# A change to a kernel

A Trainium2 kernel in raw Bass. Each change is traced through the code before it is run; then its result is given, and at the end why.

## The inputs

From the reference program:

~~~python
D_MODEL = 1024
BATCH = 1
SEQ = 1024
DEPTH = 2
GRID_W = 64
EPS = 1e-6
A_HEADS = 8
A_HEAD_DIM = D_MODEL // 16
A_WIDTH = A_HEADS * A_HEAD_DIM
CONV_WIDTH = 3
B_GROUPS = 4
B_GROUP_DIM = D_MODEL // 8
B_WIDTH = B_GROUPS * B_GROUP_DIM
EVEN_IN = 4 * A_WIDTH + 2 * B_WIDTH
EVEN_MIX = A_WIDTH + B_WIDTH
HEAD_DIM = 128
N_HEADS = D_MODEL // HEAD_DIM
N_KV_HEADS = N_HEADS // 4
Q_WIDTH = N_HEADS * HEAD_DIM
KV_WIDTH = N_KV_HEADS * HEAD_DIM
ODD_IN = 2 * Q_WIDTH + 2 * KV_WIDTH
ROPE_THETA = 10000.0
Q_BLOCK = 128
N_EVEN = (DEPTH + 1) // 2
N_ODD = DEPTH // 2
DEPTH_2 = 1
D_MIX = 2 * D_MODEL
D_POOL = D_MIX // 2
D_MLSTM = D_MIX - D_POOL
POOL_WINDOWS = (2, 4, 8, 16)
N_POOL_GROUPS = len(POOL_WINDOWS)
POOL_GROUP_DIM = D_POOL // N_POOL_GROUPS
N_HEADS_2 = 4
HEAD_DIM_2 = D_MLSTM // N_HEADS_2
QKV_BLOCK = 4
N_QKV_BLOCKS = D_MLSTM // QKV_BLOCK
CONV_WIDTH_2 = 5
CHUNK = 128
N_DIRS = 2
NEG_INF = -1e30
_drawn_inputs = setup_inputs
def setup_inputs(seed=0):
    out = dict(first_inputs(seed))
    for name, value in second_inputs(seed + 1).items():
        if name != "x":
            out[name + "_2"] = value
    return out
def setup_inputs(seed=0):
    import zlib
    import numpy as np
    out = dict(_drawn_inputs(seed))
    spreads = {}
    factors = {'norm_odd': 8.0, 'q_gain': 8.0, 'k_gain': 8.0, 'conv_b_2': 4.996}
    for name, (base, spread) in spreads.items():
        noise = np.random.default_rng([zlib.crc32(name.encode()), seed]).standard_normal(out[name].shape)
        drawn = base * np.exp(spread * noise) if base else spread * noise
        out[name] = __import__('jax').numpy.asarray(drawn.astype(out[name].dtype))
    for name, factor in factors.items():
        out[name] = (out[name] * factor).astype(out[name].dtype)
    return out
~~~

## The kernel

This version passes the check below. Parts that the changes do not touch are left out, as marked.

~~~python
from contextlib import ExitStack
import numpy as np
import concourse.bass as bass
from concourse import mybir
P = 128
S = 1024
D = 1024
KT = D // P
HALF = 512
EPS = 1e-6
F32 = mybir.dt.float32
F32R = mybir.dt.float32r
# ... lines 13 to 17 left out
HEADS, KV_HEADS = 8, 2
GROUP = HEADS // KV_HEADS
QT = S // P
# ... lines 21 to 31 left out
BASE = np.cumsum([0, EVEN_IN, EVEN_OUT, ODD_IN, ODD_OUT, SEC_IN, SEC_OUT]).tolist()
# ... lines 33 to 46 left out
    def link(instruction, semaphore=None):
# ... lines 48 to 55 left out
def build(nc, x_t, weight_units, channel_params, ident_in, dft_d, dft_s, rope, edge, block_mask,
          qkv_blocks, gate_w, gate_b, pool_w, reset_mask, out):
    ctx = ExitStack()
    with ctx:
        def sem(name):
            return ctx.enter_context(nc.semaphore(name))
# ... lines 62 to 92 left out
        w_hi = keep("w_hi", [P, 2, KT * P], F32R)
        w_lo = keep("w_lo", [P, 2, KT * P], F32R)
# ... lines 95 to 100 left out
        opb_hi = keep("opb_hi", [P, KT, S], F32R)
        opb_lo = keep("opb_lo", [P, KT, S], F32R)
# ... lines 103 to 127 left out
        pt_b_lo = nc.alloc_sbuf_tensor_at("pt_b_lo", [P, QT, 2 * P], F32R, offset=at[0])
        v_all = keep("v_all", [P, KV_HEADS, 2, QT, P], F32R)
        v_hi, v_lo = v_all[:, :, 0, :, :], v_all[:, :, 1, :, :]
        pt_hi = keep("pt_hi", [P, QT, 2 * P], F32R)
        pt_lo = keep("pt_lo", [P, QT, 2 * P], F32R)
# ... lines 133 to 140 left out
        pt_b_hi = nc.alloc_sbuf_tensor_at("pt_b_hi", [P, QT, 2 * P], F32R, offset=at[0])
        k_all = keep("k_all", [P, KV_HEADS, 2, S], F32R)
# ... lines 143 to 231 left out
        pair = [ctx.enter_context(nc.psum_tensor(f"pair{i}", [P, S], F32)) for i in range(2)]
        aux = ctx.enter_context(nc.psum_tensor("aux", [P, 4 * HALF], F32))
# ... lines 234 to 238 left out
        w_split = sem("w_split")
# ... lines 240 to 243 left out
        unit_done = sem("unit_done")
        pair_free = [sem(f"pair_free{i}") for i in range(2)]
# ... lines 246 to 262 left out
        q_scaled, z_scaled = sem("q_scaled"), sem("z_scaled")
        raw_ready = sem("raw_ready")
        qhi_ready, q_ready = sem("qhi_ready"), sem("q_ready")
        bg_done, bg_free = sem("bg_done"), sem("bg_free")
        vt_ready, vtr_done, vhi_ready, v_ready = sem("vt_ready"), sem("vtr_done"), sem("vhi_ready"), sem("v_ready")
        szq_ready, s_done, neg_ready, exp_done = sem("szq_ready"), sem("s_done"), sem("neg_ready"), sem("exp_done")
        p_ready, t_done, pt_hi_ready, pt_ready = sem("p_ready"), sem("t_done"), sem("pt_hi_ready"), sem("pt_ready")
        pv_done, yq_done = sem("pv_done"), sem("yq_done")
# ... lines 271 to 286 left out
        ab_done = sem("ab_done")
        cq_ready, gr_loaded = sem("cq_ready"), [sem(f"gr_loaded{i}") for i in range(2)]
        kw_ready, upd_done, state_ready, acp_ready, h_done = (
            sem("kw_ready"), sem("upd_done"), sem("state_ready"), sem("acp_ready"), sem("h_done"))
        ht_read = sem("ht_read")
        bn_ready, rh_ready, ln_done, ht_done = sem("bn_ready"), sem("rh_ready"), sem("ln_done"), sem("ht_done")
        bd_made, m_done, shift_ready, skip_ready = (
            sem("bd_made"), sem("m_done"), sem("shift_ready"), sem("skip_ready"))
        mz_in = [sem(f"mz_in{i}") for i in range(2)]
        out_made, out_stored = sem("out_made"), [sem(f"out_stored{i}") for i in range(2)]
        def last_unit(job):
            return job if job < BASE[5] else BASE[5] + Y3_UNITS.index((job - BASE[5], 1))
        def wait_job(eng, job):
            eng.wait_ge(unit_done, last_unit(job) + 1)
        OP0 = {"even": 0, "y1": KT, "odd": 2 * KT, "y2": 3 * KT, "in": 4 * KT, "y3": 5 * KT}
        UNIT0 = {"even": BASE[0], "y1": BASE[1], "odd": BASE[2], "y2": BASE[3], "in": BASE[4], "y3": BASE[5]}
        Y0 = {"y1": 0, "y2": KT, "y3": 2 * KT}
        Y_DRAM = {"y1": y1_dram, "y2": y2_dram, "y3": y3_dram}
        THROUGH = {"y1": KT - 2, "y2": KT - 1, "y3": 2 * KT - 2}
        STORED = {"y1": (0, 0), "y2": (3, 3), "y3": (7, 6)}
        def stored(layer, n):
            return 16 * (STORED[layer][n % 2] + n // 2 + 1)
        def back(layer, k):
            before = {"y1": 0, "y2": int(k < THROUGH["y1"]),
                      "y3": int(k % KT < THROUGH["y1"]) + int(k % KT < THROUGH["y2"])}[layer]
            return 16 * (before + k // KT + 1)
        def out_buffer(h):
            return out_e if h < LAST else out_last
# ... lines 315 to 329 stand in the diff
            if h >= 1 or n in (0, 2):
                return aux[:, 0:S]
            return pair[0][:, :] if n == 5 else aux[:, S:2 * S]
        PREP_FROM = 1
        SCORES_AT = {7: (0, 8)}
        WEIGH_AT = (8, 9)
        LAST = MH - 1
        DECAY_AT = [{3: (0, 3), 4: (3, 6), 5: (6, 8), 6: (8, 11), 7: (11, 14), 8: (14, 16)}] + \
            [{1: (0, 4), 2: (4, 8), 3: (8, 12), 4: (12, 16)}] * LAST
        SPREAD = {(0, 0): (0,), (0, 1): (1, 2), (0, 2): (3, 4), (0, 3): (5, 6), (0, 4): (7,)}
        OWN = {(1, 10): (3,), (1, 11): (4,), (1, 13): (2,), (1, 14): (5,),
               (0, 0): (1,), (0, 1): (6,), (0, 2): (0,), (0, 3): (7,)}
        AT_END = {(1, 9): (4,), (1, 10): (3,), (1, 11): (5,)}
        STATS_AT = [SPREAD] * (LAST - 1) + [OWN, AT_END]
        FACTOR_AT = [5] * LAST + [4]
        SHIFT_AT = [6] * LAST + [5]
        LN_AT = [{6: (0, 1), 7: (2, 3, 4), 8: (5, 6), 9: (7,)}] * LAST + \
            [{6: (0, 1), 7: (2, 3), 8: (4, 5), 9: (6, 7)}]
        SKIP_AT = [(10, 12)] * LAST + [(10, 11)]
        TURN_AT = [(11, 14)] * LAST + [(11, 13)]
        GAIN_AT = [(12, 15)] * LAST + [(12, 14)]
        EARLY_HI = {0: 0, 1: 1, 12: 2, 13: 3}
        def sums_before(h, n, d):
            return NDIR * CH * h + NDIR * n + d
        ROWS_AT = 2
        block = ctx.enter_context(nc.Block())
        @block.sync
        def _(sp):
            loaded = [0]
            def weights_to(n):
                for u in range(loaded[0], min(n, UNITS)):
                    if u >= 3:
                        sp.wait_ge(w_split, u - 2)
# ... lines 363 to 382 left out
            for k in range(4, KT):
                sp.dma_start(xa[:, k, :], x_t[k]).then_inc(x_loaded[k], 16)
            weights_to(3)
            sp.dma_start(ident[:, :], ident_in).then_inc(consts, 16)
            sp.dma_start(tab_d[:, :, :], dft_d).then_inc(tables_in, 16)
            sp.dma_start(tab_s[:, :, :, :], dft_s).then_inc(tables_in, 16)
            for j in range(AB):
                weights_to(6 * j + 9)
                store_y("y1", 2 * j, y_a)
                store_y("y1", 2 * j + 1, y_a)
                if j == 2:
                    sp.wait_ge(rstd_ready, 1)
                    for k in range(THROUGH["y1"]):
                        sp.wait_ge(y_stored[k % 2], stored("y1", k))
                        sp.dma_start(y1_in[k], y1_dram[k]).then_inc(y_in[k], 16)
            weights_to(BASE[2] + 3)
            for k in range(KT):
                sp.wait_ge(x_done, k + 1)
                sp.dma_start(x1_dram[k], xa[:, k, :]).then_inc(x_stored, 16)
            sp.wait_ge(unit_done, BASE[2])
            sp.dma_start(rope_sb[:, :, :], rope).then_inc(rope_in, 16)
            for h in range(HEADS):
                weights_to(min(BASE[2] + 11 + 2 * h, BASE[3] + 3))
                store_y("y2", h, y_b)
                if h == HEADS - 2:
                    sp.wait_ge(unit_done, BASE[3])
                    for k in range(THROUGH["y2"]):
                        load_y("y2", k, opb_raw, KT)
# ... lines 411 to 417 stand in the diff
            sp.dma_start(blocks_d[:, :, :, :], qkv_blocks[1]).then_inc(consts_d, 16)
            sp.dma_start(bmask_d[:, :], block_mask).then_inc(consts_d, 16)
            sp.dma_start(gw_sb[:, :, :], gate_w).then_inc(consts_d, 16)
            sp.dma_start(gb_sb[:, :], gate_b).then_inc(consts_d, 16)
            sp.dma_start(edge_sb[:, :, :, :], edge).then_inc(consts_d, 16)
            for k in range(KT):
                weights_to(BASE[3] + 5 + k)
                sp.wait_ge(x_done, KT + k + 1)
                sp.dma_start(x2_dram[k], xc[:, k, :]).then_inc(x_stored, 16)
            sp.wait_ge(rstd_ready, 4)
            sp.dma_start(r_dram, rstd_c[:, :]).then_inc(r_stored, 16)
            for g in range(2):
                sp.dma_start(pw_sb[:, g, :, :], pool_w[g]).then_inc(pw_loaded[g], 16)
            for g in range(4):
                weights_to(BASE[4] + 15 + 4 * g)
                store_y("y3", 2 * g, y_d)
                store_y("y3", 2 * g + 1, y_d)
                if g + 2 < 4:
                    sp.dma_start(pw_sb[:, g % 2, :, :], pool_w[g + 2]).then_inc(pw_loaded[g % 2], 16)
                if g == 2:
                    sp.wait_ge(gate_ready, 1)
                    sp.dma_start(gate_dram[:, :], gate_rows[:, :]).then_inc(gate_stored, 16)
            def load_bm(h):
                if h >= 1:
                    sp.wait_ge(wt_made, NDIR * h)
                for d in range(NDIR):
                    sp.dma_start(bm_b[:, d, :], bm_dram[MH * d + h:MH * d + h + 1, :]
                                 .broadcast_to([P, S])).then_inc(bm_loaded, 16)
# ... lines 446 to 457 left out
            for t in range(KT):
# ... lines 459 to 461 left out
                if t == ROWS_AT:
# ... lines 463 to 468 left out
                    for d in range(NDIR):
                        for n, row in enumerate((a_row, t_row, f_row, b_row)):
# ... lines 471 to 487 left out
            sp.wait_ge(unit_done, BASE[5])
            sp.wait_ge(mz_stored[0], 16 * KT // 2)
            sp.wait_ge(mz_stored[1], 16 * KT // 2)
            def load_rows(h, half):
                if h >= 1:
                    sp.wait_ge(cq_ready, NDIR * ((CH - 1) * (h - 1) + (CH // 2 - 1 if half == 0 else CH - 1)))
                for d in range(NDIR):
                    cols = slice(0, HALF) if half == d else slice(HALF, S)
# ... lines 496 to 536 left out
            for k in range(KT):
                if k < 6:
                    sp.wait_ge(op_ready, OP0["y3"] + KT + k + 1)
                elif k == 6:
# ... lines 541 to 545 left out
            for half in range(2):
                cols = slice(half * HALF, (half + 1) * HALF)
# ... lines 548 to 553 left out
        def _(pool):
            def split(u):
                pool.wait_ge(w_loaded[u % 3], 16 * (u // 3 + 1))
                if u >= 2:
                    pool.wait_ge(unit_done, u - 1)
                    pool.wait_ge(w_split, u - 1)
                pool.tensor_copy(w_hi[:, u % 2, :], w_raw[:, u % 3, :]).then_inc(w_hi_done, 1)
                pool.wait_ge(w_hi_done, u + 1)
                pool.tensor_tensor(w_lo[:, u % 2, :], w_raw[:, u % 3, :], w_hi[:, u % 2, :],
                                   ALU.subtract).then_inc(w_split, 1)
            def split_begin(u):
                pool.wait_ge(w_first[u], 16)
                pool.tensor_copy(w_hi[:, u, 0:HALF], w_raw[:, u, 0:HALF]).then_inc(w_half, 1)
                pool.wait_ge(w_half, 2 * u + 1)
                pool.tensor_tensor(w_lo[:, u, 0:HALF], w_raw[:, u, 0:HALF], w_hi[:, u, 0:HALF],
                                   ALU.subtract).then_inc(w_half, 1)
            def split_rest(u):
                pool.wait_ge(w_loaded[u], 16)
                pool.tensor_copy(w_hi[:, u, HALF:S], w_raw[:, u, HALF:S]).then_inc(w_hi_done, 1)
                pool.wait_ge(w_hi_done, u + 1)
                pool.tensor_tensor(w_lo[:, u, HALF:S], w_raw[:, u, HALF:S], w_hi[:, u, HALF:S],
                                   ALU.subtract).then_inc(w_split, 1)
# ... lines 576 to 590 left out
            def scaled(h, n, d):
                c = n if d == 0 else CH - 1 - n
                cols = slice(c * P, (c + 1) * P)
# ... lines 594 to 598 left out
                elif h >= 1:
# ... lines 600 to 616 left out
        def _(pe):
            def unit(u, job, hi, lo, layer, kt0=0, wait_operand=False, first=True, last=True, slots=None, read=None):
                pe.wait_ge(w_split, u + 1)
                if first and job >= 2:
                    pe.wait_ge(pair_free[bank(job)], job // 2)
# ... lines 622 to 627 left out
                mm.then_inc(unit_done, 1)
            def unit_tile(u, job, hi, lo, k, kt0=0, first=True, last=True, slots=None):
                acc = pair[bank(job)]
                khi = slots[kt0 + k] if slots else kt0 + k
                wh = w_hi[:, u % 2, k * P:(k + 1) * P]
                wl = w_lo[:, u % 2, k * P:(k + 1) * P]
                for n, (w, x, kx) in enumerate(((wh, hi, khi), (wh, lo, kt0 + k), (wl, hi, khi))):
                    for half in range(2):
                        cols = slice(half * HALF, (half + 1) * HALF)
# ... lines 637 to 640 left out
            def high_products(u, k, hi, slot, acc=None, first=True):
                acc = pair[bank(u)] if acc is None else acc
                for w in (w_hi, w_lo):
                    for half in range(2):
                        cols = slice(half * HALF, (half + 1) * HALF)
                        pe.matmul(acc[:, cols], w[:, u % 2, k * P:(k + 1) * P], hi[:, slot, cols],
                                  start=(first and k == 0 and w is w_hi), stop=False)
            def low_products(u, k, lo, last, acc=None, kt0=0):
                acc = pair[bank(u)] if acc is None else acc
                for half in range(2):
                    cols = slice(half * HALF, (half + 1) * HALF)
                    mm = pe.matmul(acc[:, cols], w_hi[:, u % 2, k * P:(k + 1) * P], lo[:, kt0 + k, cols],
                                   start=False, stop=(last and k == KT - 1))
                return mm
            def first_pair(u, layer, hi, lo, slots=tuple(range(KT)), last=True, free=None, between=None, begun=0,
                           acc=None):
                pe.wait_ge(w_split, u + 1)
                pe.wait_ge(pair_free[bank(u)], u // 2)
# ... lines 659 to 661 left out
                pe.wait_ge(w_split, u + 2)
                pe.wait_ge(pair_free[bank(u + 1)], (u + 1) // 2)
# ... lines 664 to 670 left out
                mm.then_inc(unit_done, 1)
# ... lines 672 to 677 left out
                mm.then_inc(unit_done, 1)
            def norm_stats(n, acc, o):
                pe.wait_ge(acc_ready, (KT - 1) * (n + 1))
                for half in range(2):
                    cols = slice(half * HALF, (half + 1) * HALF)
                    mm = pe.matmul(o[:, cols], ones[:, :], acc[:, cols], start=True, stop=True)
                mm.then_inc(stat_done, 1)
            def half_products(u, job, half, hi, lo, kt0, first, last, between=None):
                cols = slice(half * HALF, (half + 1) * HALF)
                for k in range(KT):
                    wh = w_hi[:, u % 2, k * P:(k + 1) * P]
                    wl = w_lo[:, u % 2, k * P:(k + 1) * P]
                    slot = HI_SLOT[kt0 + k]
                    for n, (w, x) in enumerate(((wh, hi[:, slot, cols]), (wh, lo[:, kt0 + k, cols]),
                                                (wl, hi[:, slot, cols]))):
                        mm = pe.matmul(pair[bank(job)][:, cols], w, x, start=(first and k == 0 and n == 0),
# ... lines 694 to 697 left out
            def half_stats(half, acc, last, o):
                cols = slice(half * HALF, (half + 1) * HALF)
# ... lines 700 to 702 left out
            def last_pair(u, job, hi, lo):
                pe.wait_ge(w_split, u + 1)
                pe.wait_ge(pair_free[bank(job)], job // 2)
                half_products(u, job, 0, hi, lo, 0, True, False)
                pe.wait_ge(w_split, u + 2)
# ... lines 708 to 717 left out
            for half in range(2):
                cols = slice(half * HALF, (half + 1) * HALF)
# ... lines 720 to 723 left out
                for n, (w, x) in enumerate(((w_hi, op_hi), (w_hi, op_lo), (w_lo, op_hi))):
                    pe.matmul(pair[0][:, cols], w[:, 0, 0:P], x[:, 0, cols], start=(n == 0), stop=False)
            for k in range(1, KT + LAG):
                if k < KT:
                    if k == KT // 2:
                        pe.wait_ge(w_split, 1)
                    pe.wait_ge(op_ready, k + 1)
                    mm = unit_tile(0, 0, op_hi, op_lo, k)
                    if k == KT - 1:
                        mm.then_inc(unit_done, 1)
                if k >= LAG:
                    if k == LAG:
                        pe.wait_ge(w_half, 4)
                    if k == LAG + KT // 2:
                        pe.wait_ge(w_split, 2)
                    mm = unit_tile(1, 1, op_hi, op_lo, k - LAG)
            mm.then_inc(unit_done, 1)
# ... lines 741 to 753 left out
                    else:
                        pe.matmul(o, parts[:, 2 * k1, :], tab_d[:, 0, :], start=True, stop=False)
                        mm = pe.matmul(o, parts[:, 2 * k1 + 1, :], tab_d[:, 1, :], start=False, stop=True)
                mm.then_inc(fft1_done, 1)
            def fft_time(j):
                pe.wait_ge(spec_ready, j + 1)
                for k1 in range(RADIX):
                    o = aux[:, k1 * P:(k1 + 1) * P]
                    pe.matmul(o, spec[:, k1, 0:P], tab_s[:, 0, k1, :], start=True, stop=False)
                    mm = pe.matmul(o, spec[:, k1, P:2 * P], tab_s[:, 1, k1, :], start=False, stop=True)
                mm.then_inc(fft2_done, 1)
            for j in range(AB):
                for i in range(6):
                    u = 6 * j + i
                    if u >= 2:
                        unit(u, u, op_hi, op_lo, "even", read=even_read if u == BASE[1] - 1 else None)
                    if i == (3 if j == 0 else 1):
                        fft_channels(j)
                    if i == (4 if j == 0 else 2):
                        fft_time(j)
            first_pair(BASE[1], "y1", op_hi, op_lo)
            for e in range(2, KT):
                unit(BASE[1] + e, BASE[1] + e, op_hi, op_lo, "y1")
            def v_transpose(g):
                pe.wait_ge(vt_ready, g + 1)
                if g >= 1:
                    pe.wait_ge(v_ready, g)
                for t in range(QT):
# ... lines 782 to 787 stand in the diff
                    norm_stats(1, acc_a, aux[:, 0:S])
                unit(BASE[2] + 2 * g + 1, BASE[2] + 2 * g + 1, opb_hi, opb_lo, "odd")
                pe.wait_ge(qsq, g + 1)
                if g == 0:
                    pe.wait_ge(rstd_ready, 2)
                else:
                    pe.wait_ge(qrstd, g)
                for half in range(2):
# ... lines 796 to 820 stand in the diff
                    pe.wait_ge(bg_free, 6 * h + 2 + c)
                else:
                    pe.wait_ge(qrstd, KV_HEADS)
                pe.matmul(side_bank(h, 2 + c), ones[:, :], sq_b[:, c * HALF:(c + 1) * HALF],
                          start=True, stop=True).then_inc(qstat, 1)
            def scores(t):
                h, i = t // QT, t % QT
                if i == 0:
                    pe.wait_ge(qhi_ready, KV_HEADS + h + 1)
                    pe.wait_ge(v_ready, KV_HEADS)
                if t >= 2:
                    pe.wait_ge(exp_done, t - 1)
                b = (t % 2) * S
                g = h // GROUP
                rows = slice(i * P, (i + 1) * P)
                for n, (a, k) in enumerate(((q_hi, k_hi), (q_hi, k_lo), (q_lo, k_hi))):
                    if i == 0 and n == 2:
                        pe.wait_ge(q_ready, KV_HEADS + h + 1)
                    for half in range(2):
                        cols = slice(half * HALF, (half + 1) * HALF)
                        mm = pe.matmul(aux[:, b + half * HALF:b + (half + 1) * HALF],
                                       a[:, h % 2, rows], k[:, g, cols],
                                       start=(n == 0), stop=(n == 2))
                mm.then_inc(s_done, 1)
            def turn(t):
                pe.wait_ge(p_ready, t + 1)
                if t >= 1:
                    pe.wait_ge(pt_ready, t)
                else:
                    pe.wait_ge(bg_free, 6)
                for k in range(QT):
                    mm = pe.transpose(pair[0][:, k * P:(k + 1) * P],
                                      prob[:, t % 2, k * P:(k + 1) * P], ident[:, :])
                mm.then_inc(t_done, 1)
            def weigh_half(m, half):
                if half == 0:
                    pe.wait_ge(pt_ready, 2 * m + 2)
                    if m >= 1:
                        pe.wait_ge(yq_done, m)
                g = m // 4 // GROUP
                p_hi, p_lo = weights_of(m)
                for k in range(half * QT // 2, (half + 1) * QT // 2):
                    for n, (v, p) in enumerate(((v_hi, p_hi), (v_hi, p_lo), (v_lo, p_hi))):
                        mm = pe.matmul(pair[1][:, HALF:HALF + 2 * P], v[:, g, k, :], p[:, k, :],
# ... lines 865 to 874 stand in the diff
            piece(0, 1, 0, (2, 3))
# ... lines 876 to 882 stand in the diff
                    if i == 0:
# ... lines 884 to 894 stand in the diff
                    piece(h + 1, 1, 0, (i - 4,))
                elif i >= 4:
                    piece(h + 1, 1, (i - 4) // 2, (3,) if i % 2 else (0, 1, 2))
            for t in range(QT * HEADS):
                h, i = t // QT, t % QT
                if i == 4 and h + 1 < HEADS:
                    q_stats(h + 1, 1)
                turn(t)
                if i == 6:
                    beside(t)
                if t + 2 < QT * HEADS:
                    scores(t + 2)
                if t // 2 > DEFERRED:
                    weigh_half(t // 2 - 1, t % 2)
                if i != 6:
                    beside(t)
                if h == HEADS - 1 and i >= QT - 2:
                    if i == QT - 2:
                        pe.wait_ge(w_split, BASE[3] + 1)
                        pe.wait_ge(exp_done, QT * HEADS - 1)
                    for k in ((0, 1, 2) if i == QT - 2 else (3, 4)):
                        pe.wait_ge(hi_ready, OP0["y2"] + k + 1)
                        high_products(BASE[3], k, opb_hi, k, aux[:, 0:S])
                if i % 2 and t // 2 < DEFERRED:
                    for half in range(2):
                        weigh_half(t // 2, half)
            for half in range(2):
                weigh_half(4 * HEADS - 1, half)
            def values_read():
                pe.wait_ge(yq_done, 4 * HEADS)
            pe.wait_ge(pt_ready, QT * HEADS)
            first_pair(BASE[3], "y2", opb_hi, opb_lo, free=values_read, begun=5, acc=aux[:, 0:S])
            for e in range(2, KT):
                unit(BASE[3] + e, BASE[3] + e, opb_hi, opb_lo, "y2")
                if e == 3:
                    pe.wait_ge(bdt_ready, 3 * KT)
                    pe.wait_ge(x_done, KT + 1)
                    for i in range(3 * KT):
                        t, which = i // 3, i % 3
                        pos = (t if which < 2 else KT + t) * 16
                        mm = pe.matmul(aux[:, pos:pos + 16], bdt[:, i, :], gw_sb[:, which * KT + t, :],
                                       start=(which != 1), stop=(which != 0))
                    mm.then_inc(weff_done, 1)
            pe.wait_ge(weff_ready, 1)
            def gates(t):
                for half in range(2):
                    cols = slice(half * HALF, (half + 1) * HALF)
# ... lines 942 to 958 left out
            for g in range(4):
                for i in range(4):
# ... lines 961 to 963 left out
                    if i >= 2:
# ... lines 965 to 969 left out
                        for half in range(2):
                            cols = slice(half * HALF, (half + 1) * HALF)
# ... lines 972 to 991 left out
            def prepare(h, n):
                if h == 0:
# ... lines 994 to 996 left out
                    if order == 4:
                        pe.wait_ge(pair_free[0], (BASE[5] - 2) // 2 + 1)
# ... lines 999 to 1005 left out
                if n < 2:
                    for half in range(2):
                        cols = slice(half * HALF, (half + 1) * HALF)
# ... lines 1009 to 1040 left out
            pe.wait_ge(pair_free[1], (BASE[5] - 1) // 2 + 1)
            def inside(h, m):
# ... lines 1043 to 1051 left out
                mm = pe.matmul(pair[0][:, d * HALF:d * HALF + VE], kw_t[:, h % 2, d, c * P:(c + 1) * P],
# ... lines 1053 to 1056 left out
            for h in range(MH):
                for m in range(NDIR * CH):
# ... lines 1059 to 1061 left out
                    if n >= 1:
                        pe.wait_ge(state_ready, NDIR * ((CH - 1) * h + n - 1) + d + 1)
                        pe.wait_ge(cq_ready, NDIR * ((CH - 1) * h + n - 1) + d + 1)
                        for i in range(2):
                            mm = pe.matmul(pair[0][:, d * HALF:d * HALF + VE], cq[:, n % 2, d, i, :],
# ... lines 1067 to 1070 left out
                    elif h + 1 < MH:
# ... lines 1072 to 1104 left out
            for n, (e, i) in enumerate(Y3_UNITS):
                if n == 2:
                    pe.wait_ge(w_split, BASE[5] + n + 1)
                    for k in range(KT):
                        pe.wait_ge(hi_ready, OP0["y3"] + KT + k + 1)
                        high_products(BASE[5] + n, k, o_hi, HI_SLOT[KT + k], pair[bank(BASE[5])], first=False)
                    for k in range(KT):
                        pe.wait_ge(op_ready, OP0["y3"] + KT + k + 1)
                        mm = low_products(BASE[5] + n, k, o_lo, True, pair[bank(BASE[5])], kt0=KT)
                    mm.then_inc(unit_done, 1)
                elif 3 <= n < 2 * KT - 2:
# ... lines 1116 to 1119 left out
        def _(act):
# ... lines 1121 to 1141 left out
            def y_hi(layer, k, src, hi, slot=None):
                if layer == "y1" and k < THROUGH["y1"]:
                    act.wait_ge(even_read, k + 1)
                else:
                    act.wait_ge(unit_done, UNIT0[layer])
# ... lines 1147 to 1166 left out
            for j in range(AB):
# ... lines 1168 to 1171 left out
                link(act.activation(bu[:, :, :].rearrange("p a b -> p (a b)"), pair[u % 2][:, :],
                                     ACT.Copy), bu_ready)
                signal(pair_free[u % 2])
# ... lines 1175 to 1177 left out
                link(act.activation(ax_sb[:, :], pair[(u + 1) % 2][:, :], ACT.Copy), ax_ready)
                signal(pair_free[(u + 1) % 2])
# ... lines 1180 to 1201 left out
            for e in range(KT):
                act.wait_ge(x_done, e + 1)
                gained(e, xa, "norm_odd", opb_hi)
# ... lines 1205 to 1209 left out
            def raw_square(c, cols):
                act.wait_ge(q_scaled, c + 1)
# ... lines 1212 to 1224 left out
            whole = slice(0, S)
            for g in range(KV_HEADS):
# ... lines 1227 to 1235 left out
            def columns(c):
                return slice(c * HALF, (c + 1) * HALF)
            def q_square_half(h, c):
                raw_square(KV_HEADS + 2 * h + c, columns(c))
            def q_swap_half(h, c):
                raw_swap(columns(c))
            def q_sums(h, c):
                act.wait_ge(qstat, KV_HEADS + 2 * h + c + 1)
                link(act.activation(rstd_b[:, columns(c)], side_bank(h, 2 + c), ACT.Copy))
                signal(bg_free)
            def q_hi_head(h):
                if h >= 2:
                    act.wait_ge(s_done, QT * (h - 1))
                split_hi(KV_HEADS + h, q_hi[:, h % 2, :], whole)
            def gate_silu(h):
                act.wait_ge(z_scaled, 2 * h + 2)
                link(act.activation(sz_q[:, h % 2, :], sz_q[:, h % 2, :], ACT.Silu), szq_ready)
            def exponentials(t):
                act.wait_ge(neg_ready, t + 1)
                if t >= 2:
                    act.wait_ge(t_done, t - 1)
                link(act.activation(prob[:, t % 2, :], aux[:, (t % 2) * S:(t % 2 + 1) * S], ACT.Exp,
                                     bias=stat_b[:, t % 2, 0:1], scale=SCORE_SCALE,
                                     accum_out=stat_b[:, t % 2, 1:2]), exp_done)
            def turned(t):
                act.wait_ge(t_done, t + 1)
                m = t // 2
                if m >= 1:
                    act.wait_ge(pv_done, m if m <= DEFERRED else m - 1)
                link(act.activation(weights_of(m)[0][:, :, (t % 2) * P:(t % 2 + 1) * P],
                                     pair[0][:, :].rearrange("p (k q) -> p k q", k=QT),
                                     ACT.Copy), pt_hi_ready)
            for c in range(2):
                q_square_half(0, c)
                q_swap_half(0, c)
            for c in range(2):
                q_sums(0, c)
            head_ln(rstd_b[:, :], whole)
            head_rstd()
            q_hi_head(0)
            exponentials(0)
            for t in range(QT * HEADS):
                h, i = t // QT, t % QT
# ... lines 1279 to 1286 stand in the diff
                    q_swap_half(h + 1, 0)
                if i == 1:
                    gate_silu(h)
                if beside and i == 3:
                    q_square_half(h + 1, 1)
                    q_sums(h + 1, 0)
                    q_swap_half(h + 1, 1)
                if beside and i == 4:
                    head_ln(rstd_b[:, :], whole)
                if beside and i == 5:
                    head_rstd()
                    q_hi_head(h + 1)
                if not beside and i >= 3:
                    y_hi("y2", i - 3, opb_raw[:, i - 3, :], opb_hi)
            for k in range(QT - 3, KT - 1):
                y_hi("y2", k, opb_raw[:, k, :], opb_hi)
            y_hi("y2", KT - 1, y_b[:, (KT - 1) % 2, :], opb_hi)
            for k in range(KT):
                act.wait_ge(x_done, KT + k + 1)
                link(act.activation(op_hi[:, k, :], xc[:, k, :], ACT.Copy, scale=gain_both[:, k:k + 1]), hi_ready)
                square(2, k, xc, sq_c, acc_c)
            norm_ahead(eps2_col)
            act.wait_ge(stat_done, 3)
            link(act.activation(rstd_g[:, :], aux[:, S:2 * S], ACT.Ln, bias=eps2_col[:, :], scale=1.0 / D))
            act.wait_ge(stat_done, 4)
            link(act.activation(rstd_c[:, :], aux[:, 0:S], ACT.Ln, bias=eps_col[:, :], scale=1.0 / D))
            link(act.activation(rstd_g[:, :], rstd_g[:, :], ACT.Exp, scale=-0.5), rstd_ready)
            link(act.activation(rstd_c[:, :], rstd_c[:, :], ACT.Exp, scale=-0.5), rstd_ready)
            act.wait_ge(x_stored, 32 * KT)
# ... lines 1316 to 1336 left out
            def gate_factors():
                d0, d1 = slice(0, MH), slice(32, 32 + MH)
# ... lines 1339 to 1349 left out
            def take(h, n):
# ... lines 1351 to 1356 left out
                chunks = slice(4 * (n % 2), 4 * (n % 2) + 4)
                if n < 2:
                    dst = kw_t[:, b, n, :]
                elif n < 4:
# ... lines 1361 to 1375 left out
            def decayed(h, q):
# ... lines 1377 to 1382 left out
                cols = slice(c * P, (c + 1) * P)
# ... lines 1384 to 1417 left out
            def sum_copy(h, m):
# ... lines 1419 to 1423 left out
                link(act.activation(num_a[:, n % 2, d, :], pair[0][:, d * HALF:d * HALF + VE],
# ... lines 1425 to 1463 left out
            for half in range(2):
                cols = slice(half * HALF, (half + 1) * HALF)
# ... lines 1466 to 1473 left out
        def _(dve):
# ... lines 1475 to 1496 left out
            def free(unit_no):
                signal(pair_free[unit_no % 2])
# ... lines 1499 to 1504 left out
            for half, (made, done) in enumerate(((x_half_hi, x_half_op), (hi_ready, op_ready))):
                cols = slice(half * HALF, (half + 1) * HALF)
# ... lines 1507 to 1523 left out
            for j in range(AB):
# ... lines 1525 to 1547 left out
                link(dve.tensor_tensor(u_pad[:, 1:S + 1], pair[u % 2][:, :], ax_sb[:, :], ALU.mult), prod_done)
# ... lines 1549 to 1558 left out
                by_token(sz_b[:, :], pair[u % 2][:, :])
# ... lines 1560 to 1571 left out
                link(dve.tensor_tensor(cv[:, :], pair[u % 2][:, :], cv[:, :], ALU.mult))
# ... lines 1573 to 1580 left out
                by_token(y_a[:, 1, :], pair[u % 2][:, :])
# ... lines 1582 to 1587 left out
            def add_residual(unit0, k, x):
                job = unit0 + k
                wait_job(dve, job)
                src = aux[:, 0:S] if job == BASE[3] else pair[bank(job)][:, :]
                link(dve.tensor_tensor(x[:, k, :], src, x[:, k, :], ALU.add), x_done)
                signal(pair_free[bank(job)])
            for k in range(KT):
                add_residual(BASE[1], k, xa)
                gained_low(k, xa, col("norm_odd", k), OP0["odd"], opb_hi, opb_lo)
# ... lines 1597 to 1613 left out
            whole = slice(0, S)
            for g in range(KV_HEADS):
                u = BASE[2] + 2 * g
                wait_job(dve, u)
                by_token(q_raw[:, 0, :], pair[u % 2][:, :])
                signal(q_scaled)
# ... lines 1620 to 1623 left out
                by_token(prob[:, g, :], pair[u % 2][:, :])
# ... lines 1625 to 1631 left out
            def q_rotate_half(h, c):
                rotate(KV_HEADS + 2 * h + c, "q_gain", slice(c * HALF, (c + 1) * HALF))
            def head_columns(c):
                return slice(c * HALF, (c + 1) * HALF)
            def q_token_half(h, c):
                u = BASE[2] + 4 + 2 * h
                if c == 0:
                    dve.wait_ge(bg_done, 2 * h + 1)
                else:
                    dve.wait_ge(unit_done, u + 1)
                cols = head_columns(c)
                link(dve.tensor_tensor(q_raw[:, 0, cols], side_bank(h, c), rstd_a[:, cols], ALU.mult), q_scaled)
                signal(bg_free)
                if c == 1:
                    signal(pair_free[u % 2])
            def z_token_half(h, c):
                u = BASE[2] + 5 + 2 * h
                if c == 0:
                    dve.wait_ge(bg_done, 2 * h + 2)
                else:
                    dve.wait_ge(unit_done, u + 1)
                cols = head_columns(c)
                link(dve.tensor_tensor(sz_q[:, h % 2, cols], side_bank(h, 4 + c), rstd_a[:, cols], ALU.mult),
                     z_scaled)
                signal(bg_free)
                if c == 1:
                    signal(pair_free[u % 2])
            def q_lo_head(h):
                split_lo(KV_HEADS + h, q_lo[:, h % 2, :], q_hi[:, h % 2, :], whole)
# ... lines 1661 to 1667 left out
            def normalise(t):
                dve.wait_ge(exp_done, t + 1)
                link(dve.reciprocal(stat_b[:, t % 2, 3:4], stat_b[:, t % 2, 1:2]))
                link(dve.tensor_scalar(prob[:, t % 2, :], prob[:, t % 2, :], stat_b[:, t % 2, 3:4], None,
                                ALU.mult), p_ready)
            def turned_low(t):
                dve.wait_ge(pt_hi_ready, t + 1)
                cols = slice((t % 2) * P, (t % 2 + 1) * P)
                p_hi, p_lo = weights_of(t // 2)
                low_part(p_lo[:, :, cols], pair[0][:, :].rearrange("p (k q) -> p k q", k=QT),
                         p_hi[:, :, cols], pt_ready)
            def gate_values(n):
                h, m = n // 4, n % 4
                dve.wait_ge(pv_done, n + 1)
                if m == 0:
                    dve.wait_ge(szq_ready, h + 1)
                    if h >= 2:
                        dve.wait_ge(y_stored[h % 2], stored("y2", h - 2))
                cols = slice(m * 2 * P, (m + 1) * 2 * P)
                link(dve.tensor_tensor(y_b[:, h % 2, cols], pair[1][:, HALF:HALF + 2 * P],
                                sz_q[:, h % 2, cols], ALU.mult), yq_done)
                if m == 3:
                    signal(y_made)
            for c in range(2):
                q_token_half(0, c)
            for c in range(2):
                q_rotate_half(0, c)
            scale_head(KV_HEADS)
            q_lo_head(0)
            for c in range(2):
                z_token_half(0, c)
            maxima(0)
            maxima(1)
            normalise(0)
            for t in range(QT * HEADS):
                h, i = t // QT, t % QT
                beside = h + 1 < HEADS
                if beside and i in (1, 3):
                    q_token_half(h + 1, i // 2)
                if beside and h >= 1 and i == 0:
# ... lines 1708 to 1717 stand in the diff
                if t + 2 < QT * HEADS:
                    maxima(t + 2)
                if beside and i == 5:
                    q_lo_head(h + 1)
                m = t // 2 - 1
                if m >= 0 and t % 2 == (0 if m < DEFERRED else 1):
                    gate_values(m)
                if beside and i in (3, 4):
                    q_rotate_half(h + 1, i - 3)
            gate_values(4 * HEADS - 1)
            for k in range(KT - 1):
                low(k, opb_raw[:, k, :], OP0["y2"], opb_hi, opb_lo)
            low(KT - 1, y_b[:, (KT - 1) % 2, :], OP0["y2"], opb_hi, opb_lo)
            def block_diagonal(dst, blocks, mask, done=None):
                link(dve.tensor_tensor(dst.rearrange("p (m o) -> p m o", o=4),
                                       blocks.unsqueeze(1).broadcast_to([P, 32, 4]),
                                       mask[:, :].unsqueeze(2).broadcast_to([P, 32, 4]), ALU.mult), done)
            for k in range(KT):
                dve.wait_ge(x_loaded[k], 32)
                add_residual(BASE[3], k, xc)
                gained_low(k, xc, gain_both[:, k:k + 1], OP0["in"], op_hi, op_lo)
                accumulate(2, k, sq_c, acc_c, acc_g)
                if k < 2:
                    dve.wait_ge(consts_d, 80)
                    for i in range(12 * k, 12 * k + 12):
                        block_diagonal(bdt[:, i, :], blocks_d[:, i % 3, i // 3, :], bmask_d, bdt_ready)
                if k == 3:
                    dve.wait_ge(weff_done, 1)
                    link(dve.tensor_copy(gw_eff[:, :, :].rearrange("p a b -> p (a b)"),
                                         aux[:, 0:2 * KT * 16]), weff_ready)
            def token_scaled(u, dst, done=None):
                wait_job(dve, u)
                link(dve.tensor_tensor(dst, pair[u % 2][:, :], rstd_g[:, :], ALU.mult), done)
# ... lines 1751 to 1772 left out
            for g, w in enumerate(WINDOWS):
# ... lines 1774 to 1808 left out
            d0, d1 = slice(0, MH), slice(32, 32 + MH)
# ... lines 1810 to 1948 left out
            for h in range(MH):
                for n in range(CH):
# ... lines 1951 to 1953 left out
                    elif h >= 1:
# ... lines 1955 to 2000 left out
            def last_sum(half):
                cols = slice(half * HALF, (half + 1) * HALF)
                dve.wait_ge(half_done, half + 1)
                link(dve.tensor_tensor(xf[:, KT - 1, cols], pair[bank(BASE[5] + KT - 1)][:, cols],
                                       xf[:, KT - 1, cols], ALU.add), x_done)
            def final(half, k):
                cols = slice(half * HALF, (half + 1) * HALF)
# ... lines 2008 to 2019 left out
def _tables():
# ... lines 2021 to 2038 left out
    for g, w in enumerate(WINDOWS):
# ... lines 2040 to 2055 left out
        cols, k0 = b if isinstance(b, tuple) else (b, 0)
# ... lines 2057 to 2059 left out
def kernel(**inputs):
# ... lines 2061 to 2072 left out
    for g in range(KV_HEADS):
        units += _units(w, [cols(HEADS + g)[pair_order], cols(HEADS + KV_HEADS + g)])
    for h in range(HEADS):
        units += _units(w, [cols(h)[pair_order], cols(HEADS + 2 * KV_HEADS + h)])
# ... lines 2077 to 2113 left out
~~~

## The check

Each version is built for the chip and then run in the instruction-level simulator with its race detector on. The run must end, and the outputs must be finite and agree with the reference within bounds. A version can fail by a data race, a semaphore race, a deadlock, NaN or inf, wrong values, a read of memory that it has not written, or a refusal by the build. The simulator fills memory that was never written with NaN and refuses most reads of bytes that still belong to an earlier tile.

## Change 1, to the kernel above

~~~diff
--- before.py
+++ after.py
@@ -315,15 +315,15 @@
         def side_bank(h, n):
             if h >= 1:
                 return pair[1][:, 0:HALF]
-            return (pair[1][:, 0:HALF], pair[1][:, HALF:S], aux[:, 0:HALF], aux[:, HALF:S],
-                    pair[0][:, 0:HALF], pair[0][:, HALF:S])[n]
+            return (pair[0][:, 0:HALF], pair[0][:, HALF:S], aux[:, 0:HALF], aux[:, HALF:S],
+                    pair[1][:, 0:HALF], pair[1][:, HALF:S])[n]
         def bank(job):
             return (job + (job >= BASE[5])) % 2
         def updates(d):
             return pair[1][:, :] if d else aux[:, S:2 * S]
-        DEFERRED = 4 * (HEADS - 2) + 1
+        DEFERRED = 4 * (HEADS - 2)
         def weights_of(m):
-            return (pt_b_hi, pt_b_lo) if m > DEFERRED and m % 2 == 0 else (pt_hi, pt_lo)
+            return (pt_b_hi, pt_b_lo) if m > DEFERRED and m % 2 != DEFERRED % 2 else (pt_hi, pt_lo)
         PREP = 6
         FIRST_PREP = (0, 1, 2, 4, 5, 3)
         def prep_bank(h, n):
@@ -411,7 +411,7 @@
                     sp.wait_ge(s_done, QT * HEADS)
                     for k in (0, 1, 2, 3, 6, 7, 4, 5):
                         if k == 4:
-                            sp.wait_ge(pv_done, 4 * HEADS - 1)
+                            sp.wait_ge(pv_done, 4 * HEADS)
                         sp.dma_start(xc[:, k, :], x1_dram[k]).then_inc(x_loaded[k], 16)
             weights_to(BASE[3] + 4)
             sp.wait_ge(op_ready, OP0["y2"] + KT)
@@ -782,6 +782,24 @@
                     mm = pe.transpose(aux[:, 2 * HALF + t * P:2 * HALF + (t + 1) * P],
                                       prob[:, g, t * P:(t + 1) * P], ident[:, :])
                 mm.then_inc(vtr_done, 1)
+            def piece(h, which, c, quarters):
+                u = BASE[2] + 4 + 2 * h + which
+                cols = slice(c * HALF, (c + 1) * HALF)
+                bank = side_bank(h, 4 * which + c)
+                if quarters[0] == 0:
+                    pe.wait_ge(w_split, u + 1)
+                    if h == 1 and which == 0 and c == 0:
+                        pe.wait_ge(z_scaled, 1)
+                    elif h >= 1:
+                        pe.wait_ge(bg_free, 6 * h + 4 * which + c)
+                for k in range(2 * quarters[0], 2 * quarters[-1] + 2):
+                    wh = w_hi[:, u % 2, k * P:(k + 1) * P]
+                    wl = w_lo[:, u % 2, k * P:(k + 1) * P]
+                    for n, (w, x) in enumerate(((wh, opb_hi), (wh, opb_lo), (wl, opb_hi))):
+                        mm = pe.matmul(bank, w, x[:, k, cols], start=(k == 0 and n == 0),
+                                       stop=(k == KT - 1 and n == 2))
+                if quarters[-1] == 3:
+                    mm.then_inc(bg_done if c == 0 else unit_done, 1)
             for g in range(KV_HEADS):
                 unit(BASE[2] + 2 * g, BASE[2] + 2 * g, opb_hi, opb_lo, "odd", wait_operand=(g == 0))
                 if g == 0:
@@ -796,25 +814,10 @@
                     cols = slice(half * HALF, (half + 1) * HALF)
                     mm = pe.matmul(aux[:, cols], ones[:, :], sq_b[:, cols], start=True, stop=True)
                 mm.then_inc(qstat, 1)
+                if g == KV_HEADS - 1:
+                    pe.wait_ge(pair_free[0], (BASE[2] + 4) // 2)
+                    piece(0, 0, 0, (0, 1, 2, 3))
                 v_transpose(g)
-            def piece(h, which, c, quarters):
-                u = BASE[2] + 4 + 2 * h + which
-                cols = slice(c * HALF, (c + 1) * HALF)
-                bank = side_bank(h, 4 * which + c)
-                if quarters[0] == 0:
-                    pe.wait_ge(w_split, u + 1)
-                    if h == 1 and which == 0 and c == 0:
-                        pe.wait_ge(q_scaled, KV_HEADS + 1)
-                    elif h >= 1:
-                        pe.wait_ge(bg_free, 6 * h + 4 * which + c)
-                for k in range(2 * quarters[0], 2 * quarters[-1] + 2):
-                    wh = w_hi[:, u % 2, k * P:(k + 1) * P]
-                    wl = w_lo[:, u % 2, k * P:(k + 1) * P]
-                    for n, (w, x) in enumerate(((wh, opb_hi), (wh, opb_lo), (wl, opb_hi))):
-                        mm = pe.matmul(bank, w, x[:, k, cols], start=(k == 0 and n == 0),
-                                       stop=(k == KT - 1 and n == 2))
-                if quarters[-1] == 3:
-                    mm.then_inc(bg_done if c == 0 else unit_done, 1)
             def q_stats(h, c):
                 pe.wait_ge(qsq, KV_HEADS + 2 * h + c + 1)
                 if h >= 1:
@@ -865,10 +868,8 @@
                                        start=(k == 0 and n == 0), stop=(k == QT - 1 and n == 2))
                 if half == 1:
                     mm.then_inc(pv_done, 1)
-            pe.wait_ge(pair_free[0], (BASE[2] + 4) // 2)
+            piece(0, 0, 1, (0, 1, 2, 3))
             pe.wait_ge(pair_free[1], (BASE[2] + 4) // 2)
-            for c in range(2):
-                piece(0, 0, c, (0, 1, 2, 3))
             piece(0, 1, 0, (0, 1))
             q_stats(0, 0)
             q_stats(0, 1)
@@ -876,7 +877,7 @@
             piece(0, 1, 1, (0, 1, 2, 3))
             scores(0)
             scores(1)
-            piece(1, 0, 0, (0, 1))
+            piece(1, 0, 0, (0, 1, 2))
             def beside(t):
                 h, i = t // QT, t % QT
                 if h == HEADS - 1:
@@ -884,11 +885,11 @@
                         piece(h, 1, 1, (0, 1, 2, 3))
                     return
                 if i == 0:
-                    piece(h + 1, 0, 0, (0, 1, 2, 3) if h >= 1 else (2, 3))
+                    piece(h + 1, 0, 0, (0, 1, 2, 3) if h >= 1 else (3,))
                 if i == 1:
-                    piece(h + 1, 0, 1, (0,))
+                    piece(h + 1, 0, 1, (0, 1, 2) if h + 1 == HEADS - 1 else (0,))
                 if i == 2:
-                    piece(h + 1, 0, 1, (1, 2, 3))
+                    piece(h + 1, 0, 1, (3,) if h + 1 == HEADS - 1 else (1, 2, 3))
                 if i == 3:
                     q_stats(h + 1, 0)
                 if i >= 4 and h + 1 == HEADS - 1:
@@ -1279,8 +1280,10 @@
                 beside = h + 1 < HEADS
                 if beside and i == 4:
                     q_sums(h + 1, 1)
+                if h == HEADS - 1 and t + 1 < QT * HEADS:
+                    exponentials(t + 1)
                 turned(t)
-                if t + 1 < QT * HEADS:
+                if h < HEADS - 1:
                     exponentials(t + 1)
                 if beside and i == 1:
                     q_square_half(h + 1, 0)
@@ -1708,10 +1711,12 @@
                     z_token_half(h, 1)
                 if not beside and i < 2:
                     z_token_half(h, i)
+                if h == HEADS - 1 and t + 1 < QT * HEADS:
+                    normalise(t + 1)
                 turned_low(t)
                 if beside and h + 1 < HEADS - 1 and i == 5:
                     z_token_half(h + 1, 0)
-                if t + 1 < QT * HEADS:
+                if h < HEADS - 1:
                     normalise(t + 1)
                 if beside and i == 5:
                     scale_head(KV_HEADS + h + 1)
~~~

### Trace

1. The diff, hunk by hunk.
- `side_bank(0, n)`: q halves move to `pair[0]`, z halves to `pair[1]`. `DEFERRED` goes from 25 to 24, and the parity test of `weights_of` is now against `DEFERRED % 2`.
- sync: the `xc` slots 4 and 5 now wait for `pv_done` 32 instead of 31.
- PE: `piece` is defined earlier; for head 1 it waits `z_scaled` 1 instead of `q_scaled` KV_HEADS + 1.
- PE: `piece(0, 0, 0, ...)` runs before `v_transpose(1)`, behind the `pair_free[0]` wait; the c=1 piece follows the loop.
- PE: quarters are regrouped for `piece(1,0,0)` and for `piece(7,0,1)`.
- ACT and DVE: in head 7, `exponentials(t+1)` precedes `turned(t)` and `normalise(t+1)` precedes `turned_low(t)`.

2. Bank swap and parity. EVEN_IN is 3072 columns, 24 units of 128, then 8, so BASE[2] = 32. Head 0's q unit is 36, its z unit 37. `signal(pair_free[u % 2])` gives index 0 for q and 1 for z, which is now also the pair each occupies. The Trainium skill gives 512 fp32 per bank, so each half is its own bank and DVE's read of `pair[0][:, 0:HALF]` does not meet PE's write of `pair[0][:, HALF:S]`.

3. Is `pair[0]` free at the earlier piece? `pe.wait_ge(pair_free[0], (BASE[2] + 4) // 2)` is 18: jobs 0, 2, ..., 34, the last being the K unit of g=1. Between there and the old place PE, apart from the piece itself, touches only `aux` (`v_transpose`). The c=1 piece uses the other bank of the pair, covered by the same wait. `piece(0,1,*)` comes after `pair_free[1]` >= 18, jobs 1 to 35. Both closed.

4. Could the earlier wait hang, with DVE freeing job 34 only after the transposes PE now delays? DVE reads job 34 in `by_token(q_raw[:, 0, :], pair[u % 2][:, :])`, before `by_token(prob[:, g, :], ...)`, the tile the transpose needs. The signal itself is in a left-out line. No printed line places it behind `vtr_done`. The weights of unit 36 need `unit_done` 35 in `split`, which unit 34 already gave. Nothing printed forms a cycle.

5. Does the earlier `bg_done` 1 let DVE overwrite `q_raw` too soon? `q_token_half(0, 0)` still stands after the whole g loop in DVE's order. The loop's tail is left out; the printed lines show no dependence of the overwrite on `bg_done` beyond the product itself. `q_stats(0, c)` still waits `qrstd` KV_HEADS before writing `aux`.

6. `piece(1, 0, 0)` writes `pair[1][:, 0:HALF]`, whose last user is z of head 0, c=0. `z_token_half(0, 0)` reads it and increments `z_scaled` to 1, the awaited value, and only DVE printed lines increment it. DVE reaches it after q's rotation and `q_lo_head(0)`; the latter needs `q_stats(0, *)`, issued before on PE. For c=1, `bg_free` 6+0+1 = 7 includes `q_token_half(1,0)`. `turn(0)` waits `bg_free` 6, so both q halves have left `pair[0]`. The first `weigh_half` needs `pt_ready` 2, hence `turn(0)`, hence z's second half has left `pair[1][:, HALF:S]`.

7. Quarters. `(0,1,2)` gives k 0 to 5, `(3,)` gives 6 and 7: start at k=0, stop at k=7, one increment. For head 7, `piece(7,0,1)` waits `bg_free` 43 = 42 + `q_token_half(7,0)`, which DVE runs at i=1 before anything that needs that piece. `q_token_half(7,1)` at i=3 follows the piece's end at i=2. The open group in `pair[1][:, 0:HALF]` is not cleared by `weigh_half`, which starts groups in the other bank.

8. `DEFERRED` = 24 on PE: m = 0..23 at t = 2m+1; t = 48, 49 weigh nothing; t = 50, 51 weigh m=24; t = 63 finishes m=30; m=31 after the loop. DVE: m=23 at t=48, m=24 at t=51, m=30 at t=63, m=31 after. `weigh_half(24, 0)` needs `yq_done` 24, given at DVE t=48. Counts agree.

9. Weight buffers: m ≤ 24 in `pt`; 25, 27, 29, 31 in `pt_b`; 26, 28, 30 in `pt`. `turned` waits `pv_done` m for m ≤ 24, else m−1. m=24: 24, so m=23 has been read. m=25: 24, new buffer. m=26: 25, m=24 read. m=27: 26, m=25 read. m=31: 30, m=29 read. Is `pt_b` used too early by one pair? Its `at[0]` offsets, taken just before `v_all` and `k_all`, suggest the g=0 parts; at 8 KiB each equals one g's share. Group 0 serves heads 0 to 3, m ≤ 15, and m=25 is head 6, behind `pv_done` 24. Safe under that layout.

10. `xc[4]`, `xc[5]`: with the old value 31 the last `pt_b` reader was m=30; now it is m=31, so 32 is exactly its completion. Can sync hang on it? Before it, sync has issued weights up to BASE[3]+2 and loaded y2 tiles 0 to 6; PE's `high_products` before the last weighing need only k ≤ 4 and `w_split` BASE[3]+1. DVE needs `x_loaded` only after `gate_values(31)`. No cycle.

11. Head 7's new order, t=56: ACT `exponentials(57)` needs `neg_ready` 58 (DVE's `maxima(57)` at t=55) and `t_done` 56 (turn 55). DVE: `z_token_half(7,0)`, then `normalise(57)` on `exp_done` 58, then `turned_low(56)`. PE: `turn(56)` on `p_ready` 57 and `pt_ready` 56, `scores(58)` on `exp_done` 57. None awaits something behind it. The slot `prob[:, 1]` was last read by turn 55, awaited by `t_done` 56.

12. Middle and end. t=57: `gate_silu(7)` needs `z_scaled` 16, the first DVE work of t=57. t=59: `y_hi` needs y2 tile 0, whose stores reach head 6's `gate_values(27)` at DVE t=57. t=62: `exponentials(63)` on `t_done` 62, `normalise(63)` before `turned_low(62)`; PE's `aux[:, 0:S]` reuse waits `exp_done` 63, i.e. exponentials(62). t=63 runs neither, and `h < HEADS - 1` keeps t+1 ≤ 56. `stat_b` slot t%2 is rewritten by `maxima(t+2)` after `normalise(t)` waited `exp_done` t+1.

13. Weighing. The riskiest new access is `piece(1,0,0)` over the z sums of head 0; `pe.wait_ge(z_scaled, 1)` closes it. Next is `xc[4]` over `pt_b`, closed by `pv_done` 32. The remaining doubt is the left-out place where job 34 is freed. The forecast is that the version passes.

Verdict before the run: it passes the check (chance of passing: 88 in 100).

### Result

The version passed the check. It also gave the right result on a Trainium2 chip.

## Why change 1 passed

A near version failed with a data race:

~~~text
RaceCondition: Single-core race (core 0)
WRITE(xc_95) without proper synchronization with prior op READ(pt_b_hi_90) which is DVE instruction #617, but this WRITE is only synchronized with DVE instructions through #616. The current op is SDMA packets on HWDGE queue of SP (qSPDynamicHW) engines 0,1,2,3,4,5,6,7,8,9,10,11,12,13,14,15 (#109 on engine 0).
Prior Instruction I-14200 : DVE TensorTensor wait:S[pt_hi_ready]>=64 out=[dt.float32r@pt_b_lo_80_set+128:[[2048, 128], [256, 8], [1, 128]]] in=[dt.float32@pair0_set:[[1024, 128], [1, 1024]], dt.float32r@pt_b_hi_90_set+128:[[2048, 128], [256, 8], [1, 128]]] op=AluOpType.subtract  update:S[pt_ready]++1
[cut]
~~~

From that version to this one:

~~~diff
--- before.py
+++ after.py
@@ -412,5 +412,5 @@
                     for k in (0, 1, 2, 3, 6, 7, 4, 5):
                         if k == 4:
-                            sp.wait_ge(pv_done, 4 * HEADS - 1)
+                            sp.wait_ge(pv_done, 4 * HEADS)
                         sp.dma_start(xc[:, k, :], x1_dram[k]).then_inc(x_loaded[k], 16)
             weights_to(BASE[3] + 4)
~~~

The easiest place to break was the reuse of the `pt_b` bytes by the `xc` loads. With `DEFERRED = 4 * (HEADS - 2)`, that is 24, and `m % 2 != DEFERRED % 2`, the pairs 25, 27, 29 and 31 use `pt_b_hi` and `pt_b_lo`. The last pair, t = 62 and 63, is therefore a `pt_b` pair. In the kernel before, `DEFERRED` was 25 and the pairs were 26, 28 and 30, so `pv_done` 31 was enough.

The line that holds is `sp.wait_ge(pv_done, 4 * HEADS)`. The count 32 comes from the second half of `weigh_half(31, ...)`, whose first half waits `pt_ready` 64. DVE gives 64 in `turned_low(63)`, so the count covers DVE's read as well as PE's.

The near version differs in that line alone and waits for 31, from pair 30; on PE the second half of that pair follows `turn(63)`, which waits `pt_ready` 63, so the count reaches only `turned_low(62)`. Its message names the pair: the write of `xc_95` against DVE #617 (I-14200), which waits `pt_hi_ready` >= 64, reads `pt_b_hi_90` at offset 128 and raises `pt_ready`. That is `turned_low(63)`; the wait reached only #616. PE's reads of pair 31 were likely exposed too; not run.

The rule comes from the code and the message: a load over reused bytes whose last reader is a compute engine other than the one that issues the load, with no barrier between, must wait for a count that follows that reader.

The trace in hindsight. The forecast was right. Step 10, on the buffer assignment of step 9, decided it: m=31 is now the last `pt_b` pair and 32 is its completion. The near run confirms this; it names DVE's read in `turned_low(63)`, which the same count covers through `pt_ready` 64. Steps 4 and 5 rested on left-out lines (the freeing of job 34, the tail of the g loop), and step 9 inferred the place of `pt_b` from `at[0]`. The pass settles those doubts for the simulator, and the chip gave the right result in its own run.

To carry over. When a change alters which iterations use an aliased buffer, recompute the last iteration that uses it and check that the load over those bytes waits for a count which follows every engine's read in that iteration.
